# A change to a kernel

A Trainium2 kernel in raw Bass. Each change is traced through the code before it is run; then its result is given, and at the end why.

## The inputs

From the reference program:

~~~python
D_MODEL = 1024
BATCH = 1
SEQ = 256
DEPTH = 2
GRID_W = 64
CTX_LEN = 256
HEAD_DIM = 64
ATTN_SCALE = HEAD_DIM ** -0.5
BLOCK = 128
N_MIX_HEADS = D_MODEL // HEAD_DIM
A_HEADS = N_MIX_HEADS // 2
A_KV_HEADS = A_HEADS // 4
A_WINDOW = 128
B_HEADS = N_MIX_HEADS - A_HEADS
NA_KH_MAX = 8
NA_KW = 16
NA_QCOLS = 16
NA_KCOLS = 32
C_HEADS = D_MODEL // (2 * HEAD_DIM)
C_VDIM = 2 * HEAD_DIM
ROPE_THETA = 10000.0
ROPE_AXIS_DIM = HEAD_DIM // 2
FF_DIM = 256 * math.ceil(8 * D_MODEL / (3 * 256))
N_EXPERTS = 8
TOP_K = 2
EXPERT_FF = 7 * D_MODEL // 2
LN_EPS = 1e-5
N_EVEN = (DEPTH + 1) // 2
N_ODD = DEPTH // 2
DN_ALPHA = (2 * DEPTH) ** 0.25
DN_BETA = (8 * DEPTH) ** -0.25
MASK_VALUE = -1e30
A_Q = A_HEADS * HEAD_DIM
A_KV = A_KV_HEADS * HEAD_DIM
B_W = B_HEADS * HEAD_DIM
AB_SPLITS = [A_Q, A_Q + A_KV, A_Q + 2 * A_KV, A_Q + 2 * A_KV + B_W, A_Q + 2 * A_KV + 2 * B_W]
AB_IN = A_Q + 2 * A_KV + 3 * B_W
AB_OUT = A_Q + B_W
C_QK = C_HEADS * 2 * HEAD_DIM
~~~

The reference program's inputs, by name, type and shape:

~~~text
x: float32 [1, 256, 1024]
c: float32 [1, 1024]
ctx: float32 [1, 256, 1024]
c_ctx: float32 [1024]
w_mod: float32 [2, 1024, 6144]
b_mod: float32 [2, 6144]
ln_g: float32 [2, 2, 1024]
ln_b: float32 [2, 2, 1024]
w_in_ab: float32 [1, 1024, 2304]
w_out_ab: float32 [1, 1024, 1024]
sink_a: float32 [1, 8]
rpb_b: float32 [1, 8, 15, 31]
w_in_c: float32 [1, 1024, 3072]
w_out_c: float32 [1, 1024, 1024]
lam_c: float32 [1, 4, 64]
subln_c: float32 [1, 128]
w_ffn_up: float32 [1, 1024, 5632]
w_ffn_down: float32 [1, 2816, 1024]
w_router: float32 [1, 1024, 8]
w_exp_up: float32 [1, 8, 1024, 7168]
w_exp_down: float32 [1, 8, 3584, 1024]
~~~

## The kernel

This version passes the check below. Parts that the changes do not touch are left out, as marked.

~~~python
import math
from contextlib import ExitStack
import numpy as np
import concourse.bass as bass
from concourse import mybir
F32 = mybir.dt.float32
F32R = mybir.dt.float32r
U32 = mybir.dt.uint32
I32 = mybir.dt.int32
ALU = mybir.AluOpType
ACT = mybir.ActivationFunctionType
AX = mybir.AxisListType
P = 128
D = 1024
KT = D // P
SEQ = 256
CTX = 256
# ... lines 18 to 31 left out
FT = FF // P
DU = 1 + (FT - 2) // 4
# ... lines 34 to 40 left out
LAM_INIT = 0.8 - 0.6 * math.exp(-0.3)
# ... lines 42 to 49 stand in the diff
DR = 2 * ROWS - 1
# ... lines 51 to 57 stand in the diff
PARTS = SEQ // LANE
# ... lines 59 to 66 left out
def shape_constants():
    cn = np.zeros((P, C_ALL), np.float32)
# ... lines 69 to 78 left out
    half = HD // 2
# ... lines 80 to 82 left out
    ang = np.concatenate([ar, ar, ac, ac], -1).astype(np.float32)
    ang = np.concatenate([ang, ang], -1).T
    cn[:, C_COS:C_COS + SEQ] = np.cos(ang)
# ... lines 86 to 91 stand in the diff
    cm[:, M_TRI:M_TRI + P] = np.triu(np.ones((P, P), np.float32), 1)
    cm[:, M_IOTA:M_I32] = np.arange(M_I32 - M_IOTA, dtype=np.float32)
    cm[:, M_I32:M_I32 + P] = np.arange(P) % LANE
    cm[:, M_ONE:M_ONE + P] = 1.0
    cm[:, M_SUM:M_SUM + LANE] = np.tile(np.eye(LANE, dtype=np.float32), (P // LANE, 1))
# ... lines 97 to 114 left out
def trunk(nc, x, ctx_in, vecs, consts, item_consts, w_mod, ln_g, ln_b, w_in_ab, w_out_ab, sink_a, rpb, w_in_c,
          w_out_c, lam_c, subln, w_up, w_down, w_router, w_eup, w_edown, out):
    ctx = ExitStack()
    with ctx:
        base = 16512
        def sb(name, shape, dt, off):
            return nc.alloc_sbuf_tensor_at(name, shape, dt, offset=base + off)
        def sem(name):
            return ctx.enter_context(nc.semaphore(name))
        K = 1024
        X = sb("X", [P, BLK, D], F32, 0)
        HH = sb("HH", [P, KT, TOK], F32R, 16 * K)
        HL = sb("HL", [P, KT, TOK], F32R, 32 * K)
        ROWS_AT = sb("ROWS_AT", [P, KT, TOK], F32, 32 * K)
        RAW = sb("RAW", [P, RING, CW], F32, 48 * K)
        WH = sb("WH", [P, 2, CW], F32R, 80 * K)
        WL = sb("WL", [P, 2, CW], F32R, 96 * K)
        CN = sb("CN", [P, C_ALL], F32, 112 * K)
# ... lines 133 to 135 left out
        VT = sb("VT", [P, 160], F32, o); o += 640
        ST = sb("ST", [P, KT, LANE], F32, o); o += 1024
        MODC = sb("MODC", [P, DEPTH, 48, 2], F32, o); o += 768
# ... lines 139 to 141 left out
        SM = sb("SM", [P, 384], F32, o); o += 1536
        IDX = sb("IDX", [P, 2, 8], U32, o); o += 64
        R0 = 125 * K
        assert o <= R0, o
        F = sb("F", [P, KT, TOK], F32, R0)
        ROWS_PRE = sb("ROWS_PRE", [P, 2, 512], F32, R0 + 58 * K)
# ... lines 148 to 152 left out
        V1 = sb("V1", [P, BLK, D], F32, R0 + 32 * K)
# ... lines 154 to 159 stand in the diff
        OSBX = sb("OSBX", [P, D], F32, R0 + 52 * K)
# ... lines 161 to 238 left out
        BACKR = sb("BACKR", [P, NS, 2 * P], F32R, 112 * K + 512)
# ... lines 240 to 256 left out
        CM = sb("CM", [P, CM_ALL], F32, R0 + 60 * K)
# ... lines 258 to 272 left out
        ACC = [sb(f"ACC{i}", [P, 512], F32, at) for i, at in enumerate((108 * K, 110 * K, R0 + 82624, o))]
# ... lines 274 to 306 left out
        GW = SM[:, 224:240].rearrange("p (b e) -> p b e", b=2)
        SLOTW = lambda n: SM[:, 368 + n:369 + n]
        PS = ctx.enter_context(nc.psum_tensor("PS", [P, 8, 512], F32))
# ... lines 310 to 340 stand in the diff
                move_chunk(w_out_ab[0], nh * 512, kh)
        C_UP = len(chunks)
# ... lines 343 to 345 left out
        C_DN = len(chunks)
# ... lines 347 to 350 left out
        C_IN1 = len(chunks)
# ... lines 352 to 357 left out
        C_OUT1 = len(chunks)
        for nh in range(2):
            for kh in range(2):
                move_chunk(w_out_c[0], nh * 512, kh)
# ... lines 362 to 375 stand in the diff
        early = [("weight", 0), ("weight", 1)]
        pos = {key: i for i, key in enumerate(key for key in loads if key not in early)}
        def raw(kind, c):
            if (kind, c) in early:
                return RAWF[:, c, :]
            return RAW[:, pos[kind, c] % RING, :]
        def landed(kind, c):
            if (kind, c) in early:
                return s_early[c], 16
            return s_landed[pos[kind, c] % RING], 16 * (pos[kind, c] // RING + 1)
# ... lines 386 to 398 left out
        s_stz = sem("silu_c_pad_zeroed")
# ... lines 400 to 410 stand in the diff
        s_zero = sem("zero_tile_ready")
# ... lines 412 to 422 left out
        s_sc = sem("scores_in_psum")
# ... lines 424 to 461 left out
        s_prod = sem("up_product_in_psum")
# ... lines 463 to 525 left out
        s_lame = sem("lambda_exp_done")
# ... lines 527 to 533 stand in the diff
        def n_keys(l, b):
            return CTX if l == 0 and b < 2 else TOK
# ... lines 536 to 542 stand in the diff
            return ((0, 1), (6, 7))[q][half]
# ... lines 544 to 585 left out
        PROD, QW = 7, CW // 2
        NPROD = PROD * (FT // 2 - 1)
# ... lines 588 to 614 left out
        def place(c):
            return c % 2 if c < C_DN else (c + 1) % 2
# ... lines 617 to 816 left out
        def _(gp):
# ... lines 818 to 858 left out
            for part in (0, 1, 3):
                gp.memset(ACC[part][:, :], 0.0).then_inc(s_ini, 1)
# ... lines 861 to 863 left out
        def _(pe):
            mm = nc.tensor.matmul
# ... lines 866 to 874 left out
            nc.tensor.transpose(PS[:, 7, 112:160], VRN[:, :], CN[0:48, C_ID:C_ID + 48]).then_inc(s_vt, 1)
            def mod_columns(u):
                pe.wait_ge(s_modrow, u + 1)
                bank, at = column_place(u)
                for h in range(2):
                    last = nc.tensor.transpose(PS[:, bank, at + h * P:at + (h + 1) * P], mod_row(u)[:, h, :], ident)
                last.then_inc(s_modcol, 1)
# ... lines 882 to 888 stand in the diff
                for k in range(2):
                    for j in range(4):
# ... lines 891 to 896 stand in the diff
                    if dt >= 6:
# ... lines 898 to 902 left out
            def first_half(t, w, j, ks):
                for k in ks:
                    if t == 0:
                        pe.wait_ge(s_hr, k + 1)
                    cols = slice(j * P, (j + 1) * P)
                    mm3(PS[:, tile_bank(0, t), :], kview("s", WH[:, w, :])[:, k, cols], kview("s", WL[:, w, :])[:, k, cols],
                        HH[:, k, :], HL[:, k, :], k == 0, False)
            pe.wait_ge(s_silu, 2)
            pe.wait_ge(s_stz, 1)
            turn_tokens(range(0, 4))
# ... lines 913 to 919 stand in the diff
            mod_chunk(MQ + 1)
            pe.wait_ge(s_modc, 1)
            turn_tokens(range(4, 6))
            first_half(1, 0, 1, range(0, 4))
# ... lines 924 to 930 stand in the diff
            first_half(3, 1, 1, range(0, 4))
# ... lines 932 to 950 left out
            def h_halves():
                for n, b in enumerate(ln_blocks(0)):
# ... lines 953 to 963 left out
                    for dt in range(KT):
                        bank, at = half_place(1, turn, dt)
# ... lines 966 to 969 left out
# ... lines 970 to 977 stand in the diff
                    last = nc.tensor.transpose(PS[:, bank, at + n * P:at + (n + 1) * P],
# ... lines 979 to 981 left out
            def turn_context(part):
# ... lines 983 to 987 left out
                for dt in range(4 * part, 4 * part + 4):
                    bank, at = half_place(2, 1, dt)
# ... lines 990 to 993 left out
            def early_pair(ps, h, w, q, toks):
# ... lines 995 to 997 left out
                for j in range(2):
                    cols = slice(j * P, (j + 1) * P)
# ... lines 1000 to 1019 left out
            def project(l):
# ... lines 1021 to 1044 left out
                for kind in plan:
# ... lines 1046 to 1064 left out
                    else:
                        toks = lat if (l == 1 and kind == "q") else every
                        for j in range(2):
# ... lines 1068 to 1073 stand in the diff
                        if t[0] + b - t0 >= PB:
                            pe.wait_ge(s_qdr, t[0] + b - PB + 1)
                    for kh in range(2):
                        w = split_ready(c)
                        for b in range(BLK):
                            for k in range(4):
                                tk = slice(b * P, (b + 1) * P)
                                last = mm3(PS[:, tile_bank(l, t[0] + b), :], HH[:, kh * 4 + k, tk], HL[:, kh * 4 + k, tk],
                                           kview("m", WH[:, w, :])[:, k, :], kview("m", WL[:, w, :])[:, k, :],
                                           kh == 0 and k == 0, kh == 1 and k == 3)
                            if kh == 1:
# ... lines 1085 to 1095 stand in the diff
                    nk = n_keys(0, b)
# ... lines 1097 to 1114 left out
                def weigh(i, b, g, pair):
# ... lines 1116 to 1124 left out
                                      start=(kt == 0), stop=(kt == nk // P - 1))
# ... lines 1126 to 1148 stand in the diff
                    turn(i, b, g, 3)
# ... lines 1150 to 1153 left out
            def attention1():
                pe.wait_ge(s_qdr, NT0 + NT1)
                pe.wait_ge(s_rope, N_ROPE // 2)
                def scores(i):
                    gi, (b, g) = NG0 + i, groups[1][i]
                    for j in range(4):
                        if i >= 1:
                            pe.wait_ge(s_exp, 4 * (gi - 1) + j + 1)
                        qt, half, kt = head_of(1, g, j)
                        hp = slice(half * HD, half * HD + HD)
                        mm(PS[:, S1_BANKS[j], :], QT[hp, qt, b * P:(b + 1) * P], KTT[hp, kt, :],
# ... lines 1165 to 1175 left out
                def weigh(i):
# ... lines 1177 to 1179 left out
                    pe.wait_ge(s_otr, NG0)
# ... lines 1181 to 1188 left out
                def turn_block(q):
                    pe.wait_ge(s_ob, q + 1)
                    pe.wait_ge(s_exp, 4 * (NG0 + NG1))
# ... lines 1192 to 1234 left out
            def ffn():
# ... lines 1236 to 1253 left out
                def product(st, m):
# ... lines 1255 to 1264 left out
                    pe.wait_ge(*quarter_ready(n, s_qlo, s_lo))
                    hi, lo = ((HH[:, 0:4, 0:CTX], HL[:, 0:4, 0:CTX]), (HH[:, 4:8, 0:CTX], HL[:, 4:8, 0:CTX]),
# ... lines 1267 to 1269 left out
                    for j in range(2):
                        cols = slice(j * P, (j + 1) * P)
# ... lines 1272 to 1274 left out
                    last.then_inc(s_prod, 1)
# ... lines 1276 to 1280 left out
                for i, (nh, u, nk, k0) in enumerate(units):
                    w = split_ready(c)
# ... lines 1283 to 1289 stand in the diff
                    for n, b in enumerate(ln_blocks(1)):
                        tk = slice(b * P, (b + 1) * P)
                        for k in range(nk):
                            last = mm3(PS[:, y_bank(1, nh, b), :], down_hi(i)[:, k, tk], down_lo(i)[:, k, tk],
                                       kview(kind, WH[:, w, :])[:, k, :], kview(kind, WL[:, w, :])[:, k, :],
# ... lines 1295 to 1302 stand in the diff
                        last.then_inc(s_dn, 1)
# ... lines 1304 to 1319 stand in the diff
                for k in (0, 4, 1, 5, 2, 6, 3, 7):
# ... lines 1321 to 1324 left out
                    lane = k % 4 * LANE
# ... lines 1326 to 1335 left out
                tri, one = CM[:, M_TRI:M_TRI + P], CM[:, M_ONE:M_ONE + P]
# ... lines 1337 to 1346 left out
                mm(PS[:, 2, 8:16], one, MASKS[:, 0, :], start=False, stop=True).then_inc(s_rk, 1)
                spin(1, 4)
                pe.wait_ge(s_pr, 1)
                mm(PS[0:NC, 3, 16:24], one[0:NC, 0:NC], CMPR, start=True, stop=True).then_inc(s_nd, 1)
# ... lines 1351 to 1681 left out
        def _(act):
            fn = nc.scalar.activation
            done = [0]
            def split(upto):
                for c in range(done[0], min(upto, C_MOE)):
                    act.wait_ge(*landed("weight", c))
                    if c >= 2:
                        act.wait_ge(*used[c - 2])
                    fn(WH[:, place(c), 0:width(c)], raw("weight", c)[:, 0:width(c)], ACT.Copy).then_inc(s_hi, 1)
                    done[0] = c + 1
            act.wait_ge(s_vtc, 1)
            for s in range(2):
                fn(ST[:, :, s], VT[:, 96 + 8 * s:104 + 8 * s], ACT.Silu).then_inc(s_silu, 1)
            def gate_out(p, s):
                for half in range(2):
                    act.wait_ge(s_gps, (0, 4, 8, 10)[p] + (2 * (1 - s if p == 0 else s) if p < 2 else 0) + half + 1)
                    dst = GATE3 if p == 3 else GATE[:, s, :]
                    fn(dst[:, half * 512:(half + 1) * 512], PS[:, gate_bank(p, s, half), :], ACT.Copy)\
# ... lines 1700 to 1706 stand in the diff
                for dt in dts:
                    act.wait_ge(s_hps, dt + 1)
                    fn(F[:, dt, :], PS[:, token_bank(dt), :], ACT.Copy).then_inc(s_xt, 1)
            def modulate_first(half):
                act.wait_ge(s_xt, 4 * half + 4)
                act.wait_ge(s_modc, half + 1)
                for dt in (4 * half + 2, 4 * half + 3):
                    for s, lo in ((1, 0), (0, CTX)):
# ... lines 1715 to 1731 stand in the diff
                        if h == 3 and s == 1:
# ... lines 1733 to 1743 left out
            def project(l):
                t = 0 if l == 0 else NT0
                for c, tiles in projection(l):
# ... lines 1747 to 1749 left out
                    for cols, dst in tiles:
                        act.wait_ge(s_qps, t + 1)
                        if isinstance(dst, str):
                            for kv in range(A_KV):
                                for half in range(2):
                                    last = fn(KTT[half * HD:(half + 1) * HD, kv, :],
                                              PS[kv * HD:(kv + 1) * HD, tile_bank(l, t), cols], ACT.Copy)
                            last.then_inc(s_qdr, 1)
# ... lines 1758 to 1763 stand in the diff
                gs = groups[0]
# ... lines 1765 to 1774 left out
                def block_hi(i):
                    b, g = gs[i]
# ... lines 1777 to 1782 stand in the diff
                for j in range(4):
                    exps(0, gs[0][0], j)
                for i, (b, g) in enumerate(gs):
# ... lines 1786 to 1790 left out
                    for j in range(4):
                        n = 4 * i + j
                        act.wait_ge(s_ptp, n + 1)
# ... lines 1794 to 1802 stand in the diff
                    block_hi(i)
            def attention1():
                def exps(i):
                    gi = NG0 + i
                    for j in range(4):
                        act.wait_ge(s_nm, NG0 + 4 * i + j + 1)
                        fn(S[:, gi % 2, j, :], PS[:, S1_BANKS[j], :], ACT.Exp, bias=NM(gi)[:, j:j + 1],
                           scale=-1.0, accum_out=SU(gi)[:, j:j + 1]).then_inc(s_exp, 1)
                def turned(i):
                    for j in range(2):
                        n = pts_before(NG0 + i) + j
                        act.wait_ge(s_ptp, n + 1)
                        fn(PT[:, n % 2, :], PS[:, 2 + n % 2, :], ACT.Copy).then_inc(s_ptc, 1)
                def squares(i):
                    q, g = i // 4, i % 4
                    act.wait_ge(s_osb, i + 1)
                    for h in range(2):
                        at = 2 * g + h
                        fn(TQ[:, :], osb1(q)[:, at * P:(at + 1) * P], ACT.Square,
                           accum_out=SS(q)[:, at:at + 1]).then_inc(s_sqa, 1)
# ... lines 1823 to 1947 left out
            for st in range(1, FT // 2):
# ... lines 1949 to 1951 left out
                act.wait_ge(s_prod, n + 1)
                act.wait_ge(s_mul, 2 * st)
                fn(COMB[:, :], PS[:, product_bank(n), :], ACT.Copy).then_inc(s_first, 1)
# ... lines 1955 to 1959 left out
                if st == FT // 2 - 1:
                    act.wait_ge(s_prod, n + 4)
# ... lines 1962 to 1970 left out
            for i in range(len(units)):
                if i == 0:
                    gate_out(1, 0)
                    gate_out(1, 1)
# ... lines 1975 to 1984 stand in the diff
            h_router()
            act.wait_ge(s_lp, 1)
            fn(LSUM[:, :], PS[:, 4, 0:SEQ], ACT.Copy).then_inc(s_ll, 1)
# ... lines 1988 to 1991 left out
            def gathered(i, half):
                act.wait_ge(s_gat, i * 2 + (half + 1))
                for dt in range(4 * half, 4 * half + 4):
                    at = dt % 4 * SMALLS
# ... lines 1996 to 2007 left out
            def out_hi(j, nh, i, end):
# ... lines 2009 to 2011 left out
                fn(YSH[:, j, :], PS[:, 4 + j, :], ACT.Identity, bias=SM[:, 373:374], scale=SLOTW(j)).then_inc(s_y, 1)
            def out_last_hi(j):
                act.wait_ge(s_yg, j + 1)
                fn(YSH[:, j, :], YG[:, j, :], ACT.Identity, bias=SM[:, 373:374], scale=SLOTW(j)).then_inc(s_yh, 1)
# ... lines 2016 to 2190 left out
        def _(dve):
# ... lines 2192 to 2196 left out
            def link(ins):
                ins.then_inc(chain_sem[0], 1)
                chain[0] += 1
                dve.wait_ge(chain_sem[0], term[0] + chain[0])
            def split(upto):
                for c in range(done[0], min(upto, C_MOE)):
                    dve.wait_ge(s_hi, c + 1)
                    n = width(c)
                    v.tensor_tensor(WL[:, place(c), 0:n], raw("weight", c)[:, 0:n], WH[:, place(c), 0:n].bitcast(F32),
                                    ALU.subtract).then_inc(s_lo, 1)
                    done[0] = c + 1
# ... lines 2208 to 2210 left out
            for l in range(DEPTH):
                for seg in (1, 4):
                    at = VT[:, l * 48 + seg * 8:l * 48 + seg * 8 + 8]
                    link(v.tensor_scalar(at, at, 1.0, None, ALU.add))
            def mod_columns(u):
                dve.wait_ge(s_modcol, u + 1)
                bank, at = column_place(u)
                ps = PS[:, bank, at:at + 256].rearrange("p (h j q) -> p h j q", h=2, j=4)[:, :, :, 0:2]
                if u < MOD_PRE:
                    cols = MODC[:, 0, 0:16, :].rearrange("p (h u j) s -> p h u j s", h=2, u=2)[:, :, u, :, :]
                    bias = VT[:, 0:16].rearrange("p (h u j) -> p h u j", h=2, u=2)[:, :, u, :]
                else:
                    l, seg = divmod(u, 6)
                    cols = MODC[:, l, seg * 8:seg * 8 + 8, :].rearrange("p (h j) s -> p h j s", h=2)
# ... lines 2225 to 2232 stand in the diff
                            last = v.tensor_scalar(F[:, dt, lo:lo + 256], F[:, dt, lo:lo + 256], MODC[:, 0, 8 + dt, s:s + 1],
                                                   MODC[:, 0, dt, s:s + 1], ALU.mult, ALU.add)
                        link(last)
                    else:
                        dve.wait_ge(s_hf, 4 * half + 2 * (j - 1))
# ... lines 2238 to 2249 stand in the diff
            first_split(1)
# ... lines 2251 to 2270 left out
            def h_split(h, turn, ks):
                    half, toks = half_tokens(h, turn)
                    for k in ks:
                        dve.wait_ge(s_hf, h_before[h] + turn * KT + k + 2)
                        link(v.tensor_copy(HH[:, k:k + 2, toks], F[:, k:k + 2, toks]))
                        v.tensor_tensor(HL[:, k:k + 2, toks], F[:, k:k + 2, toks],
                                        HH[:, k:k + 2, toks].bitcast(F32), ALU.subtract).then_inc(s_hr, 1)
# ... lines 2278 to 2302 left out
            def attention0():
# ... lines 2304 to 2354 left out
                def block_lo(i):
# ... lines 2356 to 2358 left out
                    v.tensor_tensor(HL[:, 2 * g:2 * g + 2, b * P:(b + 1) * P],
                                    PS[:, 4 + i % 2, 0:256].rearrange("p (j q) -> p j q", j=2),
                                    hd.bitcast(F32), ALU.subtract).then_inc(s_otr, 1)
# ... lines 2362 to 2365 left out
                for i, (b, g) in enumerate(gs):
# ... lines 2367 to 2378 stand in the diff
                def front(i, js=range(4)):
                    gi = NG0 + i
# ... lines 2381 to 2397 left out
                def back(i):
                    gi, g = NG0 + i, i % 4
                    dve.wait_ge(s_ops, 2 * NG0 + i + 1)
# ... lines 2401 to 2413 left out
                def block_lo(q):
                    b = 2 + q
                    for half in range(2):
                        dve.wait_ge(s_oth, NG0 + 2 * q + half + 1)
                        dst = slice(half * 4, half * 4 + 4)
                        v.scalar_tensor_tensor(HL[:, dst, b * P:(b + 1) * P],
# ... lines 2420 to 2425 stand in the diff
                for i in range(NG1):
# ... lines 2427 to 2445 left out
            def residual_block(p, nh, b, between=None):
# ... lines 2447 to 2449 left out
                if p == 1:
                    dve.wait_ge(s_dn, nh * (DU + 3) + DU + i)
# ... lines 2452 to 2523 left out
            def fold_router():
                g, b = (VT[:, 112 + 8 * (4 + r):120 + 8 * (4 + r)] for r in range(2))
                shift, scale = (MODC[:, 1, 8 * (3 + r):8 * (4 + r), 0] for r in range(2))
                link(v.tensor_tensor(MODF[:, 0, :], scale, b, ALU.mult))
                v.tensor_tensor(MODF[:, 0, :], MODF[:, 0, :], shift, ALU.add)
                v.tensor_tensor(MODF[:, 1, :], scale, g, ALU.mult).then_inc(s_modf, 1)
            def mixer(l):
                for i, (c, _) in enumerate(projection(l)):
# ... lines 2532 to 2534 left out
                    if i >= 1:
# ... lines 2536 to 2543 stand in the diff
                else:
# ... lines 2545 to 2558 left out
            def product_lo(i):
                nh, u, nk, k0 = units[i]
                dve.wait_ge(s_gh, i + 1)
                if i == 1:
                    dve.wait_ge(s_prod, NPROD - 1)
                v.tensor_tensor(down_lo(i)[:, 0:nk, :], GT[:, k0:k0 + nk, :], down_hi(i)[:, 0:nk, :].bitcast(F32),
                                ALU.subtract).then_inc(s_gl, 1)
# ... lines 2566 to 2571 left out
            def token_sum_lo(n, dst, x, hi):
                dve.wait_ge(s_shi, n + 1)
                v.tensor_tensor(dst, x, hi.bitcast(F32), ALU.subtract).then_inc(s_slo, 1)
# ... lines 2575 to 2670 left out
                weight_sum(st, 2)
# ... lines 2672 to 2689 stand in the diff
            v.memset(SM[:, 245:246], 0.0).then_inc(s_y, 6)
            v.memset(SM[:, 246:247], 0.0).then_inc(s_sused, SPI)
# ... lines 2692 to 2704 left out
            v.tensor_tensor(DIF, M8[:, :, 1], M8[:, :, 0], ALU.subtract).then_inc(s_gx, 1)
# ... lines 2706 to 2985 left out
def in_chunks(w, axes):
    w = w.transpose(axes)
    return np.ascontiguousarray(w).reshape(*w.shape[:-2], CW)
# ... lines 2989 to 2993 left out
def kernel(**inputs):
    import concourse.bacc as bacc
    from concourse.bass_utils import run_bass_kernel_spmd
    given = {k: np.ascontiguousarray(v) for k, v in inputs.items()}
# ... lines 2998 to 3001 left out
    given["w_mod"] = mod_chunks(given["w_mod"])
# ... lines 3003 to 3008 stand in the diff
    arrays, args = {}, []
    for name in INPUTS:
        a = given[name]
        arrays["in_" + name] = a
        args.append(nc.dram_tensor("in_" + name, a.shape, mybir.dt.from_np(a.dtype), kind="ExternalInput").ap())
    args.append(nc.dram_tensor("out_0", (1, SEQ, D), F32, kind="ExternalOutput").ap())
    trunk(nc, *args)
    return run_bass_kernel_spmd(nc, [arrays], core_ids=[0]).results[0]["out_0"]
~~~

## The check

Each version is built for the chip and then run in the instruction-level simulator with its race detector on. The run must end, and the outputs must be finite and agree with the reference within bounds. A version can fail by a data race, a semaphore race, a deadlock, NaN or inf, wrong values, a read of memory that it has not written, or a refusal by the build. The simulator fills memory that was never written with NaN and refuses most reads of bytes that still belong to an earlier tile. The race detector takes semaphore waits and drains, with what follows from them, as order. Queue order serves between TensorE's matmuls and transposes, except in the row-tile case below; on another engine it does not order a compute instruction's write after an earlier compute instruction's read, whatever the distance. It also counts as data races, when nothing orders them, two engines on one PSUM bank and 32-partition quadrant, reads included; two matmuls from different row tiles of one tiling mode into one bank and quadrant; and two Pool instructions in which different Q7 cores both read or both write the same 16 partitions, the cores being counted from each operand's start partition. A wait on an engine's compute instruction covers its earlier compute instructions. Most reads of SBUF or PSUM bytes last written under another tensor's name are refused, padding included.

## Change 1, to the kernel above

~~~diff
--- before.py
+++ after.py
@@ -42,8 +42,8 @@
 CW = 2048
 MOD_UNITS = 12
 MQ = 4
-MOD_PRE, MOD_ATT, MOD_DOWN = 2, 7, 2
-MOD_LAST = MOD_PRE + MOD_ATT + MOD_DOWN
+MOD_PRE, MOD_ATT0, MOD_ATT = 2, 4, 4
+SUMMED = (2, 3, 8, 9, 10, 11)
 LANE = 32
 RING = 4
 MRING = 8
@@ -51,7 +51,8 @@
 DC = 2 * NKW - 1
 ZL = 2 * GRID_W - 1
 C_ID, C_MA, C_MB, C_COS, C_SIN, C_IOTA = 0, 128, 640, 704, 960, 1216
-C_ALL = 1224
+C_ONE, LANES_ONE = 1224, 64
+C_ALL = C_ONE + LANES_ONE
 NS = 3
 BIG = 2 * P
 SMALLS = NS * LANE
@@ -86,6 +87,8 @@
     turned_sign = np.where(np.arange(P) // 16 % 2 == 0, -1.0, 1.0)[:, None].astype(np.float32)
     cn[:, C_SIN:C_SIN + SEQ] = np.sin(ang) * turned_sign
     cn[:, C_IOTA:C_IOTA + 8] = np.arange(8, dtype=np.float32)
+    for lane in range(2):
+        cn[:, C_ONE + lane * LANE + lane] = 1.0
     return cn
 def item_constants():
     cm = np.zeros((P, CM_ALL), np.float32)
@@ -154,6 +157,11 @@
         TQ = sb("TQ", [P, P], F32, R0 + 48 * K)
         S = sb("S", [P, 2, 4, 512], F32, R0 + 58 * K)
         SX = sb("SX", [P, 4, 512], F32, 80 * K)
+        SW = sb("SW", [P, 4, 512], F32, 96 * K)
+        MSUM0 = sb("MSUM0", [P, 2, D], F32, R0 + 66 * K)
+        MSUM1 = sb("MSUM1", [P, 2, D], F32, 32 * K)
+        MSUM2 = sb("MSUM2", [P, 2, D], F32, R0 + 60 * K)
+        ROWS1 = sb("ROWS1", [P, 2, P], F32, R0 + 56 * K)
         PT = sb("PT", [P, 2, 512], F32, R0 + 74 * K)
         PT0 = sb("PT0", [P, 4, 512], F32, R0 + 74 * K)
         OSB = sb("OSB", [P, D], F32, R0 + 78 * K)
@@ -310,31 +318,38 @@
         fbias = nc.dram_tensor("bias_rows", [B_HEADS * DR, GRID_W, ZL], F32, kind="Internal").ap()
         ident = CN[:, C_ID:C_ID + P]
         def mod_row(u):
-            if u < MOD_PRE:
-                return ROWS_PRE[:, u, 0:256].rearrange("p (h q) -> p h q", h=2)
+            if u < MOD_ATT0:
+                return ROWS_PRE[:, u % 2, 0:256].rearrange("p (h q) -> p h q", h=2)
+            if u >= 10:
+                return ROWS1[:, :, :]
             return ROWS_AT[:, 4 + u % 2 * 2:6 + u % 2 * 2, TOK - P:TOK]
         def mod_place(u):
             if u < MOD_PRE:
                 return 6 + u, 0
-            if u < MOD_PRE + MOD_ATT:
-                return 7, 0
-            return (u % 2, 0) if u < MOD_LAST else (4, 0)
+            return {8: 0, 9: 4}.get(u, 7), 0
         def column_place(u):
             if u < MOD_PRE:
                 return 2 + u, 0
-            if u < MOD_PRE + MOD_ATT:
-                return 6, 0
-            return (2 + u % 2, 0) if u < MOD_LAST else (6, 0)
+            return {8: 2}.get(u, 6), 0
+        def mod_sum(u, lane):
+            if u < MOD_ATT0:
+                return MSUM0[:, lane, :]
+            return (MSUM1 if u < 10 else MSUM2)[:, u % 2, :]
+        def mod_lanes(u):
+            return range(2 if u < MOD_ATT0 else 1)
+        def summed_at(part, step):
+            steps = {"in": {i: [4 * 2 + i - 1] for i in range(1, 9)},
+                     "down": {1: [32], 2: [33], 3: [34, 35], 4: [36, 37], 5: [38, 39]},
+                     "in1": {3: [40], 4: [41], 5: [42], 6: [43], 7: [44], 8: [45], 9: [46, 47]}}
+            return steps[part].get(step, [])
         chunks = []
         def stat_chunk(w, n0):
             chunks.append(("s", w[:, n0:n0 + 256].rearrange("(k p) n -> p k n", p=P)))
         def move_chunk(w, n0, kh):
             chunks.append(("m", w[kh * 512:(kh + 1) * 512, n0:n0 + 512].rearrange("(k p) n -> p k n", p=P)))
-        wi = w_in_ab[0]
-        for n0 in (0, 256, 512, 768, 1024, 1280, 1536):
-            stat_chunk(wi, n0)
-        move_chunk(wi, 1792, 0)
-        move_chunk(wi, 1792, 1)
+        for c in range(9):
+            k = 8 if c < 7 else 4
+            chunks.append(("s" if c < 7 else "m", w_in_ab[c].rearrange("p (k n) -> p k n", k=k)))
         C_OUT0 = len(chunks)
         for nh in range(2):
             for kh in range(2):
@@ -362,14 +377,17 @@
         C_MOE = len(chunks)
         loads = []
         m_next = 0
-        for part in (("mod", 0), ("mod", 1), ("mod", 2), ("weight", 0), ("mod", 3), ("weight", 1),
+        for part in (("mod", 0), ("mod", 1), ("mod", 2), ("mod", 3), ("weight", 0), ("weight", 1),
                      ("mod", 4), ("mod", 5), ("mod", 6), ("mod", 7)):
             loads.append(part)
             m_next += part[0] == "mod"
         for c in range(2, C_MOE):
             loads.append(("weight", c))
-            chunks_here = {C_OUT0: MQ * MOD_ATT, C_DN + DU + 4: 2, C_DN + DU + 5: 2}
-            for _ in range(chunks_here.get(c, 2 * (C_DN + 2 < c <= C_DN + 2 + 2 * MOD_DOWN))):
+            mods_here = len(summed_at("in", c - 1)) if 2 <= c <= C_OUT0 else 0
+            mods_here += MQ * MOD_ATT * (c == C_OUT0)
+            mods_here += len(summed_at("down", c - C_DN - 2)) if C_DN < c < C_IN1 else 0
+            mods_here += len(summed_at("in1", c - C_IN1 - 1)) if C_IN1 < c < C_OUT1 else 0
+            for _ in range(mods_here):
                 loads.append(("mod", m_next))
                 m_next += 1
         assert m_next == MOD_UNITS * MQ
@@ -400,11 +418,15 @@
         s_modused = sem("mod_chunk_used")
         s_hi = sem("weights_hi_ready")
         s_lo = sem("weights_lo_ready")
+        s_hihalf = sem("first_weights_half_hi_ready")
+        s_lohalf = sem("first_weights_half_lo_ready")
         s_khalf = sem("first_contraction_half_used")
         s_fold = sem("norm_rows_folded")
         s_vt = sem("vectors_transposed")
         s_vtc = sem("vectors_copied")
         s_silu = sem("silu_c_ready")
+        s_modsum = sem("mod_products_summed")
+        s_modred = sem("mod_sums_in_psum")
         s_modrow = sem("mod_row_copied")
         s_modcol = sem("mod_columns_in_psum")
         s_modc = sem("mod_columns_ready")
@@ -527,7 +549,7 @@
         s_dve = sem("vector_chain")
         groups = [[(b, g) for b in range(4) for g in range(4)], [(b, g) for b in (2, 3) for g in range(4)]]
         NG0 = len(groups[0])
-        assert 2 * MOD_ATT <= NG0 - 2 and MOD_LAST + 1 == MOD_UNITS
+        assert MQ * MOD_ATT - 3 <= NG0 - 3 and MOD_PRE + MOD_ATT + len(SUMMED) == MOD_UNITS
         g_base = [0, NG0]
         pt_base = [0, 4 * NG0]
         NPT = 4 * NG0 + 2 * len(groups[1])
@@ -536,7 +558,7 @@
         def pts_before(gi):
             return 4 * gi if gi <= NG0 else 4 * NG0 + 2 * (gi - NG0)
         def probs0(gi):
-            return SX[:, :, :] if gi % 3 == 2 else S[:, gi % 3, :, :]
+            return (S[:, 0, :, :], SW[:, :, :], SX[:, :, :])[gi % 3]
         S1_BANKS = (0, 1, 7, 6)
         NG1 = len(groups[1])
         def turn1_bank(q, half):
@@ -882,7 +904,7 @@
             def mod_chunk(m):
                 u, q = divmod(m, MQ)
                 bank, at = mod_place(u)
-                if q == 0 and MOD_PRE < u < MOD_PRE + MOD_ATT:
+                if q == 0 and u >= MOD_ATT0:
                     pe.wait_ge(s_modrow, u)
                 pe.wait_ge(*landed("mod", m))
                 w = raw("mod", m).rearrange("p (k j n) -> p k j n", k=2, j=4)
@@ -891,6 +913,17 @@
                         last = mm(PS[j * LANE:(j + 1) * LANE, bank, at:at + 256], ST[:, 2 * q + k, :], w[:, k, j, :],
                                   start=(q == 0 and k == 0), stop=(q == MQ - 1 and k == 1))
                 last.then_inc(s_modused, 1)
+            def mod_reduce(u):
+                bank, at = mod_place(u)
+                pe.wait_ge(s_modsum, SUMMED.index(u) + 1)
+                pe.wait_ge(s_modrow, u)
+                for lane in mod_lanes(u):
+                    one = CN[:, C_ONE + lane * LANE:C_ONE + (lane + 1) * LANE]
+                    for j in range(4):
+                        last = mm(PS[j * LANE:(j + 1) * LANE, bank, at:at + 256], one,
+                                  mod_sum(u, lane)[:, j * 256:(j + 1) * 256],
+                                  start=lane == 0, stop=lane == len(mod_lanes(u)) - 1)
+                last.then_inc(s_modred, 1)
             def turn_tokens(dts):
                 for dt in dts:
                     pe.wait_ge(s_x[dt // 4], 64)
@@ -913,7 +946,7 @@
             for m in range(MQ):
                 mod_chunk(m)
             mod_columns(0)
-            pe.wait_ge(s_lo, 1)
+            pe.wait_ge(s_lohalf, 1)
             first_half(0, 0, 0, range(0, 2))
             mod_chunk(MQ)
             first_half(0, 0, 0, range(2, 4))
@@ -924,7 +957,7 @@
             turn_tokens(range(6, KT))
             mod_chunk(MQ + 2)
             mod_chunk(MQ + 3)
-            pe.wait_ge(s_lo, 2)
+            pe.wait_ge(s_lohalf, 2)
             first_half(2, 1, 0, range(0, 4))
             pe.wait_ge(s_xt, KT)
             mod_columns(1)
@@ -970,8 +1003,8 @@
             def turn_latents(n):
                 if n == 0:
                     pe.wait_ge(s_yread, y_read[1] + 4)
-                    pe.wait_ge(s_modrow, MOD_UNITS)
-                    pe.wait_ge(s_modc, MOD_UNITS)
+                    pe.wait_ge(s_modrow, 10)
+                    pe.wait_ge(s_modc, 10)
                 pe.wait_ge(s_xh, ln_before[1] + n + 1)
                 for dt in range(KT):
                     bank, at = half_place(2, 0, dt)
@@ -1068,6 +1101,12 @@
                             tile(toks.stop - toks.start, standing(w, plain(j * P), toks))
                     if c in (C_IN1 + 1, C_IN1 + 2):
                         turn_context(c - C_IN1 - 1)
+                    if c == 4:
+                        mod_reduce(2)
+                    if c == 6:
+                        mod_columns(2)
+                    if c == C_IN1 + 7:
+                        mod_reduce(10)
                     c += 1
                 for nh in range(1 if l == 0 else 2):
                     for b in range(BLK):
@@ -1085,11 +1124,18 @@
                                 last.then_inc(s_qps, 1)
                         if kh == 0:
                             last.then_inc(s_khalf, 1)
+                        if c == C_IN1 + 9:
+                            mod_columns(10)
+                        if c == C_IN1 + 10:
+                            mod_reduce(11)
+                        if c == C_IN1 + 11:
+                            pe.wait_ge(s_modc, 11)
+                            mod_columns(11)
                         c += 1
                     t[0] += BLK
             def attention0():
                 gs = groups[0]
-                mod_chunk(MQ * MOD_PRE)
+                mod_reduce(3)
                 pe.wait_ge(s_qdr, NT0)
                 pe.wait_ge(s_rope, N_ROPE0 // 2)
                 def scores(gi, b, g, units):
@@ -1126,23 +1172,25 @@
                     last.then_inc(s_ops, 1)
                 for i in range(2):
                     scores(i, *gs[i], (0, 1))
-                    mod_chunk(MQ * MOD_PRE + 1 + i)
+                    mod_chunk(MQ * MOD_ATT0 + i)
                     scores(i, *gs[i], (2, 3))
                 for i, (b, g) in enumerate(gs):
                     if i + 2 < len(gs):
                         scores(i + 2, *gs[i + 2], (0, 1))
-                    if i % 2 == 1 and i < 2 * MOD_ATT:
-                        u = MOD_PRE + i // 2
+                    if i == 0:
+                        mod_columns(MOD_ATT0 - 1)
+                    if i % 4 == 1 and i < MQ * MOD_ATT - 2:
+                        u = MOD_ATT0 + i // 4
                         pe.wait_ge(s_modc, u)
                         mod_columns(u)
-                    if 1 <= i < 2 * MOD_ATT - 1:
-                        mod_chunk(MQ * MOD_PRE + 2 * i + 2)
+                    if i == 0:
+                        mod_chunk(MQ * MOD_ATT0 + 2)
                     turn(i, b, g, 0)
                     turn(i, b, g, 1)
-                    if i < 2 * MOD_ATT - 1:
-                        mod_chunk(MQ * MOD_PRE + 2 * i + 3)
-                    if i == 2 * MOD_ATT:
-                        pe.wait_ge(s_modc, MOD_PRE + MOD_ATT)
+                    if i < MQ * MOD_ATT - 3:
+                        mod_chunk(MQ * MOD_ATT0 + i + 3)
+                    if i == NG0 - 2:
+                        pe.wait_ge(s_modc, MOD_ATT0 + MOD_ATT)
                         pe.wait_ge(s_scd, 4 * NG0)
                         gates(0)
                     turn(i, b, g, 2)
@@ -1283,7 +1331,7 @@
                     pe.wait_ge(s_gl, i + 1)
                     if i == DU:
                         pe.wait_ge(s_gate, 8)
-                        pe.wait_ge(s_modc, MOD_LAST)
+                        pe.wait_ge(s_modc, 9)
                     kind = chunks[c][0]
                     if i == 0:
                         pe.wait_ge(s_comb, NPROD - 2)
@@ -1295,8 +1343,6 @@
                                        u == 0 and k == 0, u == DU - 1 and k == nk - 1)
                         if u == DU - 1:
                             last.then_inc(s_dn, 1)
-                        if i in (3, 5) and n == 1:
-                            mod_columns(MOD_PRE + MOD_ATT + i // 2 - 1)
                         if (nh, u) == (1, DU - 1) and n >= 2:
                             turn_latents(n - 2)
                     if u < DU - 1:
@@ -1304,16 +1350,16 @@
                     if i == 0:
                         pe.wait_ge(s_mul, FT)
                         gates(1)
-                    if 1 <= i <= 2 * MOD_DOWN:
+                    if i == 3:
                         pe.wait_ge(s_gate, 8)
-                        for n in range(2):
-                            mod_chunk(MQ * (MOD_PRE + MOD_ATT) + 2 * (i - 1) + n)
-                    if i in (DU + 2, DU + 3):
+                        mod_reduce(8)
+                    if i == 4:
+                        mod_columns(8)
+                    if i == DU + 2:
                         pe.wait_ge(s_yread, y_read[1] + 3)
-                        for n in range(2):
-                            mod_chunk(MQ * MOD_LAST + 2 * (i - DU - 2) + n)
-                    if i == DU + 4:
-                        mod_columns(MOD_LAST)
+                        mod_reduce(9)
+                    if i == DU + 3:
+                        mod_columns(9)
                     c += 1
             def router():
                 pe.wait_ge(s_wr, 16)
@@ -1700,7 +1746,10 @@
                         .then_inc(s_gate, 1)
             def mod_row_out(u):
                 bank, at = mod_place(u)
-                act.wait_ge(s_modused, MQ * u + MQ)
+                if u in SUMMED:
+                    act.wait_ge(s_modred, SUMMED.index(u) + 1)
+                else:
+                    act.wait_ge(s_modused, MQ * u + MQ)
                 fn(mod_row(u), PS[:, bank, at:at + 256].rearrange("p (h q) -> p h q", h=2), ACT.Copy)\
                     .then_inc(s_modrow, 1)
             def tokens_out(dts):
@@ -1715,17 +1764,24 @@
                         last = fn(F[:, dt, lo:lo + 256], F[:, dt, lo:lo + 256], ACT.Identity,
                                   bias=MODC[:, 0, dt, s:s + 1], scale=MODC[:, 0, 8 + dt, s:s + 1])
                     last.then_inc(s_hf, 2)
+            def first_hi(c, half, ready):
+                cols = slice(half * CW // 2, (half + 1) * CW // 2)
+                act.wait_ge(*landed("weight", c))
+                fn(WH[:, place(c), cols], raw("weight", c)[:, cols], ACT.Copy).then_inc(ready, 1)
             tokens_out(range(0, 4))
-            split(1)
             mod_row_out(0)
+            first_hi(0, 0, s_hihalf)
             modulate_first(0)
-            split(2)
+            first_hi(1, 0, s_hihalf)
+            first_hi(0, 1, s_hi)
+            first_hi(1, 1, s_hi)
+            done[0] = 2
             tokens_out(range(4, KT))
             mod_row_out(1)
             modulate_first(1)
             def h_phase(h):
                 l, seg = h // 2, 3 * (h % 2)
-                act.wait_ge(s_modc, MOD_UNITS)
+                act.wait_ge(s_modc, 10)
                 for dt in range(KT):
                     act.wait_ge(s_hps, h_before[h] + dt + 1)
                     for s, lo in ((1, 0), (0, CTX)):
@@ -1758,6 +1814,12 @@
                         else:
                             fn(dst, PS[:, tile_bank(l, t), cols], ACT.Copy).then_inc(s_qdr, 1)
                         t += 1
+                    if c == 4:
+                        mod_row_out(2)
+                    if c == C_IN1 + 7:
+                        mod_row_out(10)
+                    if c == C_IN1 + 10:
+                        mod_row_out(11)
                     if c == C_IN1:
                         modulate(2, 1, range(0, 4))
             def attention0():
@@ -1777,6 +1839,7 @@
                     act.wait_ge(s_ops, 2 * i + 2)
                     fn(HH[:, 2 * g:2 * g + 2, b * P:(b + 1) * P],
                        PS[:, 4 + i % 2, 0:256].rearrange("p (j q) -> p j q", j=2), ACT.Copy).then_inc(s_oth, 1)
+                mod_row_out(MOD_ATT0 - 1)
                 act.wait_ge(s_lam, 1)
                 fn(LT[:, 2:4], LT[:, 0:2], ACT.Exp).then_inc(s_lame, 1)
                 sinks(0, gs[0][1])
@@ -1794,9 +1857,9 @@
                         if i >= 1 and j % 2 == 0:
                             act.wait_ge(s_ops, 2 * (i - 1) + j // 2 + 1)
                         fn(PT0[:, j, 0:nk], PS[:, 2 + n % 2, 0:nk], ACT.Copy).then_inc(s_ptc, 1)
-                    if i % 2 == 0 and i < 2 * MOD_ATT:
-                        mod_row_out(MOD_PRE + i // 2)
-                    if i == 2 * MOD_ATT:
+                    if i % 4 == 0 and i < MQ * MOD_ATT - 3:
+                        mod_row_out(MOD_ATT0 + i // 4)
+                    if i == NG0 - 2:
                         gate_out(0, 1)
                     if i == NG0 - 1:
                         gate_out(0, 0)
@@ -1975,10 +2038,10 @@
                 split(min(C_DN + i + 3, C_IN1 + 1))
                 if i + 2 < len(units):
                     product_hi(i + 2)
-                if i in (2, 4):
-                    mod_row_out(MOD_PRE + MOD_ATT + i // 2 - 1)
+                if i == 4:
+                    mod_row_out(8)
                 if i == DU + 3:
-                    mod_row_out(MOD_LAST)
+                    mod_row_out(9)
             root_table()
             norm_latents()
             mixer(1)
@@ -2225,8 +2288,32 @@
                     at = l * 48 + seg * 8
                     bias = VT[:, at:at + 8].rearrange("p (h j) -> p h j", h=2)
                 v.tensor_tensor(cols, ps, bias.unsqueeze(3).to_broadcast([P, 2, 4, 2]), ALU.add).then_inc(s_modc, 1)
-            def first_split(half):
-                for j in range(4):
+            def mod_products(part, step):
+                for m in summed_at(part, step):
+                    u, q = divmod(m, MQ)
+                    w = raw("mod", m).rearrange("p (k n) -> p k n", k=2)
+                    if q == 0:
+                        dve.wait_ge(s_silu, 2)
+                        if u < MOD_ATT0:
+                            dve.wait_ge(s_modred, SUMMED.index(u))
+                        elif u < 10:
+                            dve.wait_ge(s_prod, NPROD)
+                    dve.wait_ge(*landed("mod", m))
+                    for k in range(2):
+                        for lane in mod_lanes(u):
+                            acc, s = mod_sum(u, lane), ST[:, 2 * q + k, lane:lane + 1]
+                            if (q, k) == (0, 0):
+                                last = v.tensor_scalar(acc, w[:, k, :], s, None, ALU.mult)
+                            else:
+                                last = v.scalar_tensor_tensor(acc, w[:, k, :], s, acc, ALU.mult, ALU.add)
+                            if (k, lane) != (1, mod_lanes(u)[-1]):
+                                link(last)
+                    last.then_inc(s_modused, 1)
+                    dve.wait_ge(s_modused, m + 1)
+                    if q == MQ - 1:
+                        v.memset(SM[:, 220:221], 0.0).then_inc(s_modsum, 1)
+            def first_split(half, js=range(4)):
+                for j in js:
                     dt = 4 * half + j
                     if j < 2:
                         for s, lo in ((1, 0), (0, CTX)):
@@ -2238,12 +2325,21 @@
                     link(v.tensor_copy(HH[:, dt, :], F[:, dt, :]))
                     v.tensor_tensor(HL[:, dt, :], F[:, dt, :], HH[:, dt, :].bitcast(F32),
                                     ALU.subtract).then_inc(s_hr, 1)
-            split(1)
+            def first_lo(c, half, hi, ready):
+                cols = slice(half * CW // 2, (half + 1) * CW // 2)
+                dve.wait_ge(hi, c + 1)
+                v.tensor_tensor(WL[:, place(c), cols], raw("weight", c)[:, cols], WH[:, place(c), cols].bitcast(F32),
+                                ALU.subtract).then_inc(ready, 1)
             mod_columns(0)
             dve.wait_ge(s_modc, 1)
             dve.wait_ge(s_xt, 4)
-            first_split(0)
-            split(2)
+            first_split(0, (0,))
+            first_lo(0, 0, s_hihalf, s_lohalf)
+            first_split(0, (1, 2, 3))
+            first_lo(1, 0, s_hihalf, s_lohalf)
+            first_lo(0, 1, s_hi, s_lo)
+            first_lo(1, 1, s_hi, s_lo)
+            done[0] = 2
             mod_columns(1)
             dve.wait_ge(s_modc, 2)
             dve.wait_ge(s_xt, KT)
@@ -2367,12 +2463,14 @@
                     if i + 1 < len(gs):
                         front(i + 1, *gs[i + 1])
                     normalise(i)
-                    if i % 2 == 1 and i < 2 * MOD_ATT:
-                        mod_columns(MOD_PRE + i // 2)
+                    if i == 0:
+                        mod_columns(MOD_ATT0 - 1)
+                    if i % 4 == 1 and i < MQ * MOD_ATT - 2:
+                        mod_columns(MOD_ATT0 + i // 4)
                     if i >= 1:
                         block_lo(i - 1)
                 block_lo(NG0 - 1)
-                dve.wait_ge(s_modc, MOD_PRE + MOD_ATT)
+                dve.wait_ge(s_modc, MOD_ATT0 + MOD_ATT)
                 fold(0, 3, 0)
                 fold(1, 0, 1).then_inc(s_fold, 1)
             def attention1():
@@ -2420,6 +2518,7 @@
                                                PS[:, turn1_bank(q, half), :].rearrange("p (j q) -> p j q", j=4),
                                                SUBC[:, :], HH[:, dst, b * P:(b + 1) * P].bitcast(F32),
                                                ALU.mult, ALU.subtract).then_inc(s_otr, 1)
+                mod_columns(11)
                 front(0)
                 front(1)
                 combine(0)
@@ -2536,8 +2635,15 @@
                         rope(l, i - 1)
                     if l == 1 and 2 <= i < 2 + BLK:
                         spread(1, i - 2)
+                    mod_products("in1" if l else "in", i)
                     if l == 0 and i == 5:
                         mask_biases()
+                    if l == 0 and i == 7:
+                        mod_columns(2)
+                    if l == 1 and i == 10:
+                        mod_columns(10)
+                        dve.wait_ge(s_modc, 11)
+                        fold_router()
                 dve.wait_ge(s_rope, (N_ROPE0 if l == 0 else N_ROPE) // 2)
                 if l == 0:
                     attention0()
@@ -2672,18 +2778,17 @@
             product_lo(1)
             stage_product(FT // 2 - 1)
             for i in range(len(units)):
-                if i in (3, 5):
-                    mod_columns(MOD_PRE + MOD_ATT + i // 2 - 1)
                 split(min(C_DN + i + 3, C_IN1 + 1))
                 if i + 2 < len(units):
                     product_lo(i + 2)
+                mod_products("down", i)
+                if i == 5:
+                    mod_columns(8)
                 if i == DU:
                     dve.wait_ge(s_ln, 4)
                     residual(1, 0)
-                if i == DU + 3:
-                    mod_columns(MOD_LAST)
-                    dve.wait_ge(s_modc, MOD_LAST)
-                    fold_router()
+                if i == DU + 5:
+                    mod_columns(9)
             norm_latents()
             mixer(1)
             v.memset(SM[:, 244:245], 0.0).then_inc(s_blo, BPI)
@@ -3003,6 +3108,9 @@
     w = given["w_exp_up"].reshape(NE, 4, 2, P, 2, EFF // 512, 512).transpose((0, 5, 1, 3, 2, 4, 6))
     given["w_exp_up"] = np.ascontiguousarray(w).reshape(NE, EFF // 512, 4, P, CW)
     given["w_exp_down"] = in_chunks(given["w_exp_down"].reshape(NE, EFF // 512, 4, P, 2, 512), (0, 4, 1, 3, 2, 5))
+    w = given["w_in_ab"].reshape(D, 2304)
+    given["w_in_ab"] = np.concatenate([in_chunks(w[:, :1792].reshape(KT, P, 7, 256), (2, 1, 0, 3)),
+                                       in_chunks(w[:, 1792:].reshape(2, 4, P, 512), (0, 2, 1, 3))]).reshape(9, P, CW)
     given["consts"] = shape_constants()
     given["item_consts"] = item_constants()
     nc = bacc.Bacc("TRN2", target_bir_lowering=False, num_devices=1)
~~~

### Trace

1. The hunks in order.
- Constants: MOD_PRE=2, MOD_ATT0=4, MOD_ATT=4, SUMMED=(2,3,8,9,10,11). MOD_DOWN and MOD_LAST go.
- C_ALL grows from 1224 to 1288 floats, with one-hot columns at 1224..1287.
- New SBUF names SW, MSUM0, MSUM1, MSUM2, ROWS1.
- mod_row, mod_place, column_place; new mod_sum, mod_lanes, summed_at.
- w_in_ab chunks come from a host-packed [9,P,2048] array.
- Load order; new semaphores s_hihalf, s_lohalf, s_modsum, s_modred.
- probs0 uses S0/SW/SX.
- PE: mod_chunk wait, mod_reduce, first-half waits, project, attention0 and ffn placements.
- ACT: mod_row_out, first_hi, h_phase, project, attention0, ffn.
- DVE: mod_products, first_lo, attention0, attention1, mixer, ffn.
- Host: packing of w_in_ab.

2. Space for CN. CN starts at 112K and now takes 1288*4=5152 bytes, up 256. The tensors after it take `o`, and `assert o <= R0` guards the end at 125K. Lines 133 to 135 and 139 to 141 are left out, so the sum cannot be formed. BACKR lies at 112K+512 with 3*256*4=3072 bytes and ends at 112K+3584, inside CN's first 4096 bytes. The one-hot columns start at 112K+4896, beyond BACKR.

3. Unit counts. Loads before the weights loop: mods 0..7. "in": c=2..9 adds summed_at("in", c-1), i=1..8, giving chunks 8..15, one each. C_OUT0=9, and there 16 more, 16..31. "down" steps 1..5 add 1+1+2+2+2=8, 32..39. "in1" steps 3..9 add 6+2=8, 40..47. The total is 8+8+16+8+8=48=MOD_UNITS*MQ. The new assert holds: 16-3=13 <= 13 and 2+4+6=12.

4. Does every mod chunk meet its consumer in order? PE mod_chunk serves 0..7, then 16..31; DVE serves 8..15 and 32..47. s_modused therefore has increments from PE and DVE. DVE's 8..15 run in project(0) mixer steps 1..8, after `mod_columns(1)` on DVE, which waits for s_modcol 2, hence for unit 1 on PE (chunk 7). PE's chunk 16 follows mod_reduce(3), which waits s_modsum 2, after chunk 15. DVE's 32 comes after attention0 and its column waits for units 4..7, and so after chunk 31. Increments thus alternate in ordered blocks, and the absolute waits `dve.wait_ge(s_modused, m + 1)` are consistent: at m=8, value 8 is reached by PE before DVE adds the ninth.

5. Attention0 chunk walk. Base 16. Before the loop: chunks 16 and 17 for i=0,1. i=0: 18, then i+3=19. i=1: 20; i=12: 31. The condition i<13 gives 19..31. Complete. Units: 4 is 16..19, ends at i=0; 5 ends at i=4; 6 at i=8; 7 at i=12. ACT mod_row_out at i%4==0 and i<13: 0,4,8,12, units 4..7. PE columns at i%4==1 and i<14: i=1,5,9,13, units 4..7. DVE at the same i. Order at i=1 on PE: chunk 20 (q=0, u=5) waits s_modrow>=5, i.e. rows of 0..4 copied, at ACT i=0. At i=1 PE issues `mod_columns(4)` first, which waits modrow 5 as well. ACT's i=0 row out follows its four ptp copies, which PE issued by turns at i=0, j=3, after chunk 19. No cycle appears.

6. Does columns(3) at PE i=0 stand after the right rows? ACT `mod_row_out(MOD_ATT0 - 1)` is placed before LT Exp; it waits s_modred 2. PE mod_reduce(3) comes at attention0's head and waits s_modsum 2 and s_modrow 3. Row 2 is produced by ACT at project c==4, after s_modred 1. PE reduces 2 at c==4, after the c==4 tiles, waiting s_modsum 1: DVE products for chunks 8..11, at mixer steps i=1..4. Does DVE at step i=4 need PE beyond c==4? mixer step 4 runs split (unseen lines 2532 to 2534), then rope(l, i-1), needing tiles of c up to about 3. Products need landed chunk 11. This closes provided the split there does not outrun PE: split of weight chunk c waits for used[c-2]. At step i the prefetch is plausibly to i+2 and `used` of i; no later tile than c==4 is needed.

7. Chunk 12 (u=3, q=0) waits `s_modred >= SUMMED.index(3)=1`, at DVE step 5, after PE's c==4 reduce. MSUM0 is then free: one buffer for both lanes, [P,2,1024], and reads by PE are done when s_modred counts. Good. At step 7 DVE does mod_columns(2): needs PE `mod_columns(2)` at c==6, which needs s_modrow 3, from ACT after c==4's drains. Column bank 6 and row bank 7 lie in project's time; tile_bank is in the left-out lines. Project(0) tiles that run in banks 6 and 7 would have to avoid them. The passing code used bank 7 for units 2..8 and bank 6 for columns only in attention0, plus `PS[:, 7, 112:160]` and 6/7 for units 0 and 1 in the early project, where chunk mods ran alongside first_half tiles 0..3. Columns of units 0 and 1 used banks 2 and 3. Whether tiles at c=4..8 use 6 or 7 is not printed; the verdict does not rest on it.

8. mod_reduce arithmetic. `one` for lane 0 is [128,32] with column 0 all ones; product row 0 is the partition sum. Lane 1 has column 1 ones. start on lane 0, stop on the last. Output partitions j*32 quadrants: each quadrant's group opens with start and then lane 1 accumulates; the loop is lane outer, j inner, quadrants independent by the PSUM page's zero-region rule. Row order: original rows per j were 32 lanes of ST, with s=0,1 real. The same layout results. For u>=8 only lane 0: lane 1 columns come out zero. DVE reads 0:2 columns and adds the bias, and MODC[..,1] for u>=8 is layer 1 (units 6..11 are l=1). u=8 is l=1 seg 2, gate; u=9..11 the MLP. After attention1 only latents remain at s=0, so the context lane is unused there. fold_router uses `MODC[:, 1, ..., 0]`. But u=8 is layer 1 seg 2, gate of attention 1, for latents. Fine.

9. The contraction: w viewed "p (k n)" with k=2, n=1024, against the former "(k j n)", j=4, n=256. So column j*256.. matches `mod_sum[:, j*256:(j+1)*256]`. ST[:, 2q+k, lane] is a per-partition scalar, and ST lane s is written as Silu of s. It is [P,1] fp32. Legal, one tensor plus acc in SBUF, both at partition 0.

10. DVE chain within mod_products. First op k=0 lane 0 linked, lane 1 linked, k=1 lane 0 linked, last increments s_modused and is waited. The lone lane case: (0,0) linked, (1,0) last. Then memset of SM[:,220:221] signals s_modsum, after the wait. SM 220 repeatedly memset by DVE: same-engine write after write, with link waits between. Whether column 220 belongs to something else: GW begins at 224, 245 and 246 are signal cells; some other users are unprinted.

11. MSUM regions. MSUM0 at R0+66K..82K? [P,2,1024] fp32 is 8 KiB, R0+66K..74K. S at R0+58K has 2*4*512*4=16 KiB, so R0+58K..74K; S[:,1] is exactly 66K..74K. That explains probs0 moving to SW at 96K. SW 96K..104K overlays WL[:,0]; SX 80K..88K overlays WH[:,0]. PE reduce(3) reads MSUM0 at attention0's head; S[:,1] is unused in attention0 now, and attention1 uses S[:, gi%2] much later. SW over WL slot 0: chunk 8's place is 8%2=0, slot 0 of WH and WL. The last V chunk uses slot 0 until s_qps completes, and scores are gated by s_qdr>=NT0; so exps into SX at gi=2 were equally gated, and SW at gi=1 also. Next weight split: C_OUT0=9 is place 1 and C_OUT0+1=10 is place 0. WL[:,0] is written by DVE's split of chunk 10, and WH[:,0] by ACT's. When are these issued relative to attention0? SX already sits over WH[:,0], so ACT's hi of 10 had to be after the last gi%3==2 group read, gi=14. DVE's lo(10) follows s_hi 11. SW is used by gi=1,4,7,10,13, all earlier than 14's last read by in-order PE. Lo(10) follows ACT's hi(10), so it is ordered after SX's gi=14 reads, and gi=13 precedes them. Closed, if the hi truly follows.

12. The tensor-name rule: are SW's bytes read under another name? Exp writes SW rows [.. ,0:nk] and turns read the same. WL slot 0 is rewritten before the next mm3. Nothing is read stale.

13. MSUM1 at 32K..40K overlays HL[:, 0:2...]: HL is [P,8,512] fp32, 16 KiB, 32K..48K, so MSUM1 covers HL k=0..3. In ffn the DVE waits `s_prod, NPROD` before chunk 32: the up products use HL[:,0:4,0:CTX] for the low part ("hi, lo = HH[:,0:4,0:CTX], HL..."). Those end with NPROD. But do the down matmuls read HL through down_lo(i)? Its definition is left out. Rows ROWS_AT u=8,9 sit at k=4..7, columns 384..511, at 32K+8K.., beyond MSUM1's 40K end. u=8: 4:6; u=9: 6:8. Next, HL k=0..3 is rewritten by norm_latents and the context/latent split for layer 1. turn_latents waits `s_modrow, 10`, so F and HH/HL writes after it follow row 9, thus reduce 9. The context part, turn_context, happens at project(1), after. Closed.

14. Order in ffn for unit 9. Down steps: 1 gives 32, 2 33, 3 34,35, 4 36,37, 5 38,39. Unit 8 ends at step 3. PE `i==3`: gates-wait, mod_reduce(8) after matmuls of i=3, waits s_modsum 3 and s_modrow 8. ACT row 8 at i==4; PE columns(8) at i==4, after matmuls; DVE columns(8) at i==5 after its products. DVE product step 3 needs product_lo(5) first, needing ACT's hi(5) at i=3. ACT at i=4 does split and product_hi(6) and waits s_modred 3. PE reduce(8) after i=3 needs DVE step 3. No cycle. Unit 9 on DVE at step 5 ends; PE reduce(9) at DU+2 waits s_modsum 4 and s_modrow 9. FF_DIM=2816, FT=22, DU=1+20/4=6. So DU+2=8, units number 12. ACT row 9 at i==9, PE columns at 9, DVE columns at 11. PE turn_latents at i=11 (nh=1,u=5) n>=2 waits s_modc>=10, which DVE meets at i=11 after split and product_lo(13 absent). The matmuls of i=11 need split weights for c=C_DN+11, done earlier by upto i+3. Blocks for n=0,1 first, then turn_latents. Closed.

15. Where does DVE's `residual(1, 0)` at i==DU sit? It waits s_dn from PE's u==DU-1 of nh=0, i=5. PE waits s_modc 9 at i=6; DVE gives it at i==5, before residual. Good.

16. PSUM at ffn. Row 8 is in bank 0, row 9 in bank 4, columns 8 in bank 2, columns 9 in bank 6. Formerly 2 units used banks 0/1 and 2/3, unit 11 bank 4 and 6, with the waits `s_gate 8` and `s_yread y_read[1]+3` retained. So these reuse the same guarded banks.

17. Layer 1 project. MSUM2 at R0+60K..68K and ROWS1 at R0+56K..57K. S overlays R0+58K..74K: MSUM2 overlaps S[:,0] and part of S[:,1]. attention1's exps write S after scores; front/exp waits on s_nm from DVE. DVE front follows mod_columns(11), which needs reduce 11 finished. Closed. CM at R0+60K is loaded later; its DMA wait is unprinted. OSBX at R0+52K is 4 KiB, ending at 56K, clear of ROWS1. Is anything at R0+56K..58K or 60K..68K live in project(1)? TQ is at R0+48K, V1 at R0+32K..48K. Rope temporaries are left out.

18. PE at project(1): reduce(10) after c==C_IN1+7 waits s_modsum 5 (chunk 43, step 6) and s_modrow 10. ACT row 10 at c==C_IN1+7. columns(10) at C_IN1+9; DVE columns(10) at step 10, s_modc 11, fold_router there. Steps 7..9 do chunks 44..47, with 46,47 at 9. Reduce(11) after C_IN1+10 waits s_modsum 6. Its bank 7 was read for row 10 by ACT, covered by s_modrow 11. columns(11) at C_IN1+11 waits s_modc 11. Layer-1 chunks: C_IN1..C_IN1+11 is 12 (8 standing plus 4 moving for 1024 V columns), matching "nh in range 2, kh 2". DVE mixer steps 0..11 then. columns(11) is done in attention1. fold_router at step 10 uses segments 3 and 4 of layer 1: units 9 and 10. Both are ready.

19. Bank 6/7 in project(1). attention1's S1_BANKS are (0,1,7,6); scores there begin after s_qdr. columns(11) land in bank 6, read by DVE `mod_columns(11)` before front(0). PE's scores(0) with j=3 writes bank 6 after `pe.wait_ge(s_qdr, ...)` and s_rope, with i=0 having no s_exp wait. What orders the DVE read of bank 6 before PE's scores(0, j=3)? s_rope's N_ROPE//2 comes from rope steps, and in mixer DVE waits s_rope before attention1, so s_rope fulfils without mod_columns(11). DVE program: mixer ends, `dve.wait_ge(s_rope...)`, attention1, mod_columns(11), waiting s_modcol 12. PE program: columns(11) after C_IN1+11, then attention1, waits s_qdr, s_rope, then scores(0): bank 0, 1, 7, 6. Neither wait covers DVE's read of bank 6. Lines 1165 to 1175 fall after the mm operands; lines 1160 to 1163 are printed with `if i >= 1` as the only wait.

20. Is some wait hidden between? PE's project end: `c == C_IN1 + 11` runs `mod_columns(11)`, then c += 1, t += BLK. The printed attention1 begins at `pe.wait_ge(s_qdr, NT0 + NT1)`. No line waits s_modc 12 before scores(0). s_qdr for the last tiles: who drains V tiles in layer 1? ACT's projection handles `tiles` and increments s_qdr; if DVE drained, it would be in mixer, before attention1, so still before columns(11). Lines 1192 onward follow the definitions; the call of scores(0) could be preceded by a wait in 1192 to 1234, unprinted. Those lines are unchanged by the diff, and the before version had no unit's columns pending there: its turn_latents waited for s_modc MOD_UNITS. So no wait on s_modc 12 before scores(0) is expected in them, unless through another semaphore from DVE after it, and DVE's next work is front(0), which itself waits for scores(0).

21. The same for bank 7: row 11 in bank 7 is read by ACT, and PE columns(11) waits s_modrow 12, so that closes. Only bank 6 is open: a PE write against a DVE read, all quadrants. A matmul stream with start in bank 6 also overwrites the column values. The PSUM page of the Trainium skill says the chip does not arbitrate such a meeting, and the check counts it as a data race on any schedule.

22. Weighing. The loads, chunk counts, MSUM0/1/2 lifetimes and attention0 order close on printed lines. The open access is attention1's scores(0) into bank 6 against DVE `mod_columns(11)` reading bank 6 at its head, with s_modc 12 unawaited on PE before it. Values would probably survive on many schedules, so a race report is what is to be expected first. The remaining doubt is the unprinted lines around the calls and the builder's space for `o`.

Verdict before the run: it fails with a data race (chance of passing: 20 in 100).

### Result

The version failed with a data race.

~~~text
RaceCondition: Single-core race (core 0)
WRITE(S_75) without proper synchronization with prior op WRITE(ROWS_PRE_67) which is Activation instruction #58, but this WRITE is only synchronized with Activation instructions through #57.
Prior Instruction I-13877 : ACT Activation wait:S[mod_sums_in_psum]>=2 out=[dt.float32@ROWS_PRE_67_set+512:[[1024, 128], [1, 256]]] in=[dt.float32@PS_set+3584:[[4096, 128], [1, 256]], 0, 1, 0] func=ActivationFunctionType.Copy  update:S[mod_row_copied]++1
Current Instruction I-16240 : DVE TENSOR_TENSOR_REDUCE_ADD_MAX wait:S[scores_in_psum]>=2 out=[dt.float32@S_75_set+512:[[4096, 128], [1, 256]], dt.float32@SM_64_set+1:[[384, 128], [1, 1]]] in=[dt.float32@PS_set+512:[[4096, 128], [1, 256]], dt.float32@ZERO_57_set:[[512, 128], [1, 256]], -300000000000000000000000000000000000000, 0.125] isa_opcode=174 verify=True op_name=TENSOR_TENSOR_REDUCE_ADD_MAX rd1_en=True subdim=0 shape=CustomDveShape.TTSS imm2=0.0 row=1 perf_max=0 stateful=False 
  Fil
~~~

## Trying a fix

The prior op is ACT's `mod_row_out(3)`: it waits `mod_sums_in_psum>=2` and writes ROWS_PRE+512. The current op is DVE's in attention0: it writes S+512 after `scores_in_psum>=2`. ROWS_PRE and S both start at R0+58K, so 512 floats in is `mod_row(3)` and also `S[:, 0, 1, :]`. The change set this off with `if u < MOD_ATT0`: unit 3's row is now made at attention0's head. PE reads it in `mod_columns(MOD_ATT0 - 1)` at i=0, after the scores of groups 0 and 1, so a wait on ACT alone would leave that read exposed. The row needs bytes that attention0 spares. `ROWS_AT` rows 6:8 serve: `mod_reduce(3)` follows the projection's HL reads on PE, and row 5 comes after the read. The same missing order stands in PSUM bank 6, step 19: PE must await DVE's `mod_columns(11)`. The message is cut after "Fil".

~~~diff
--- before.py
+++ after.py
@@ -319,5 +319,5 @@
         ident = CN[:, C_ID:C_ID + P]
         def mod_row(u):
-            if u < MOD_ATT0:
+            if u < MOD_ATT0 - 1:
                 return ROWS_PRE[:, u % 2, 0:256].rearrange("p (h q) -> p h q", h=2)
             if u >= 10:
@@ -1201,4 +1201,5 @@
                     weigh(i, b, g, 1)
             def attention1():
+                pe.wait_ge(s_modc, MOD_UNITS)
                 pe.wait_ge(s_qdr, NT0 + NT1)
                 pe.wait_ge(s_rope, N_ROPE // 2)
~~~

Row 3 leaves S for HL's last 128 columns, which `block_lo` writes only from group 12 on; ACT's wait on `s_modred` 2 orders it after the projection. The new PE wait cannot block DVE, since `mod_columns(11)` precedes `front(0)` and needs only work PE has issued. No size or count changes. The risk is a fault hidden so far: the banks of the layer 1 tiles, or what lies at R0+56K to R0+68K and in SW's bytes, rests on left-out lines. Chance of passing: 62 in 100.

The patched version passed the check.

The pass bears out both edits together; neither ran alone, and a chip was not tried. By the printed lines moving row 3 cures the fault: it leaves `S`, at no cost in order. The second wait stands earlier than needed: only head 3 of `scores(0)` writes bank 6, so heads 0 to 2 lose their overlap with `mod_columns(11)`. A wait before head 3 would do.

## Why change 1 failed

Two tensors placed by offset on the same bytes need an order from every last write and read of one to the first write of the other. The check takes that order from semaphore waits and drains, with what follows from them.

Before the change only units 0 and 1 used `ROWS_PRE`. DVE's `mod_columns(0)` and `mod_columns(1)` wait for PE's column copies, which read those rows, and both stand before DVE's `attention0`. So the first write of `S` came after rows and reads. For unit 3 DVE's `mod_columns(MOD_ATT0 - 1)` comes only at `i == 0`, after `front(i + 1, ...)` and `normalise(i)`.

A chip can be harmed: the Trainium skill's architecture page says engines synchronise only through semaphores, so the scores or row 3 can be lost before PE's `mod_columns(MOD_ATT0 - 1)` reads the row (not run).

The trace in hindsight. The outcome came by another pair: steps 19 to 21 decided on bank 6, `scores(0)` against DVE `mod_columns(11)`. The message does not name it. The patched version adds `pe.wait_ge(s_modc, MOD_UNITS)` at the head of PE's `attention1`, so it no longer has it; whether it would have been reported is not run.

Step 22 is false: "attention0 order close on printed lines". Row 3 was unordered against `S`. Step 17 had S at R0+58K, yet `ROWS_PRE` was never set beside it.

Step 7 is false: "bank 6 for columns only in attention0". The earlier `column_place` also gave bank 6 to unit 11, in the ffn.

Steps 2, 6, 7, 10, 11, 13, 17 and 20 rested in part on left-out lines.

To carry over. When a change sends later units into an existing scratch buffer, list the tensors that overlap its bytes, at whatever offset they start. Check that whichever use comes second, the new units' or the other tensor's, has its first write ordered, directly or through other waits, after the last write and read of the one before it.
